# A change to a kernel

A Trainium2 kernel in Tile. Each change is traced through the code before it is run; then its result is given, and at the end why.

## The inputs

From the reference program:

~~~python
D_MODEL = 1024
BATCH = 1
SEQ = 1024
DEPTH = 1
HEAD_DIM = 64
DIL_PAIRS = ((128, 1), (512, 4), (2048, 16))
N_DIL_GROUPS = len(DIL_PAIRS)
HEADS_PER_DIL_GROUP = 4
N_DIL_HEADS = N_DIL_GROUPS * HEADS_PER_DIL_GROUP
DIL_WIDTH = N_DIL_HEADS * HEAD_DIM
DIL_OUT_WIDTH = HEADS_PER_DIL_GROUP * HEAD_DIM
N_FOX_HEADS = 8
FOX_WIDTH = N_FOX_HEADS * HEAD_DIM
FOX_BLOCK = 128
N_BRANCHES = 2
D_FF = -(-8 * D_MODEL // (3 * 256)) * 256
RMS_EPS = 1e-6
NEG_INF = -1e30
ATTN_SCALE = HEAD_DIM ** -0.5
IN_COLS = 3 * DIL_WIDTH + 3 * FOX_WIDTH + N_FOX_HEADS + N_BRANCHES * D_MODEL
kernel_name = 'hybrid_dilated_fox_gated_block'
_drawn_inputs = setup_inputs
def setup_inputs(seed: int = 0) -> dict:
    key = jax.random.key(seed)
    ks = jax.random.split(key, 13)
    f32 = jnp.float32
    def dense(k, shape, fan_in, gain=1.0):
        return jax.random.normal(k, shape, f32) * (gain * fan_in ** -0.5)
    return {
        'x': jax.random.normal(ks[0], (BATCH, SEQ, D_MODEL), f32),
        'norm_mix_g': 1.0 + 0.01 * jax.random.normal(ks[1], (DEPTH, D_MODEL), f32),
        'w_in': dense(ks[2], (DEPTH, D_MODEL, IN_COLS), D_MODEL),
        'b_fgt': jax.random.uniform(ks[3], (DEPTH, N_FOX_HEADS), f32, 1.0, 4.0),
        'b_gate': 0.01 * jax.random.normal(ks[4], (DEPTH, N_BRANCHES * D_MODEL), f32),
        'w_dil_out': dense(ks[5], (DEPTH, DIL_OUT_WIDTH, D_MODEL), DIL_OUT_WIDTH),
        'w_fox_out': dense(ks[6], (DEPTH, FOX_WIDTH, D_MODEL), FOX_WIDTH),
        'w_out': dense(ks[7], (DEPTH, D_MODEL, D_MODEL), D_MODEL),
        'norm_ffn_g': 1.0 + 0.01 * jax.random.normal(ks[8], (DEPTH, D_MODEL), f32),
        'w_ffn_in': dense(ks[9], (DEPTH, D_MODEL, 2 * D_FF), D_MODEL),
        'w_ffn_down': dense(ks[10], (DEPTH, D_FF, D_MODEL), D_FF),
        'norm_final_g': 1.0 + 0.01 * jax.random.normal(ks[11], (D_MODEL,), f32),
    }
def setup_inputs(seed=0):
    import zlib
    import numpy as np
    out = dict(_drawn_inputs(seed))
    spreads = {}
    factors = {'norm_mix_g': 8.0, 'b_gate': 30.178, 'norm_ffn_g': 34.111, 'norm_final_g': 31.996}
    for name, (base, spread) in spreads.items():
        noise = np.random.default_rng([zlib.crc32(name.encode()), seed]).standard_normal(out[name].shape)
        drawn = base * np.exp(spread * noise) if base else spread * noise
        out[name] = __import__('jax').numpy.asarray(drawn.astype(out[name].dtype))
    for name, factor in factors.items():
        out[name] = (out[name] * factor).astype(out[name].dtype)
    return out
~~~

## The kernel

This version passes the check below. Parts that the changes do not touch are left out, as marked.

~~~python
from contextlib import ExitStack
import concourse.bass as bass
import concourse.tile as tile
from concourse import bass_isa, mybir
from concourse.masks import make_identity
from concourse._compat import with_exitstack
F32 = mybir.dt.float32
F32R = mybir.dt.float32r
I32 = mybir.dt.int32
AF = mybir.ActivationFunctionType
ALU = mybir.AluOpType
PSUM = bass.MemoryType.PSUM
P = 128
D = 1024
S = 1024
KT = D // P
NT = S // P
HALF = 512
DH = 64
SCALE = DH ** -0.5
EPS = 1e-6
DIL_W = 768
FOX_W = 512
# ... lines 24 to 26 left out
DFF = 2816
NFF = DFF // P
NEG = -1e30
BIG = 1e33
SLOPES = [2.0 ** (-8.0 * k / 12.0) for k in range(1, 13)]
class Pair:
    def __init__(self, hi, lo):
        self.hi, self.lo = hi, lo
    def __getitem__(self, idx):
        return Pair(self.hi[idx], self.lo[idx])
# ... lines 37 to 53 left out
):
# ... lines 55 to 57 left out
    def pool_of(name, bufs, side="left"):
        return tc.tile_pool(name=name, bufs=bufs, side=side, reuse_waits="tile")
    wpool = ctx.enter_context(tc.tile_pool(name="wpool", bufs=2))
    cpool = ctx.enter_context(tc.tile_pool(name="cpool", bufs=1))
    small = ctx.enter_context(tc.tile_pool(name="small", bufs=4))
    right = ctx.enter_context(tc.tile_pool(name="right", bufs=1, side="right")).tile([P, 152], F32, name="right")
# ... lines 64 to 69 left out
    psd = ctx.enter_context(tc.tile_pool(name="psd", bufs=6, space=PSUM))
    psf = ctx.enter_context(tc.tile_pool(name="psf", bufs=2, space=PSUM))
    dpool = ctx.enter_context(tc.tile_pool(name="dpool", bufs=1, space=bass.MemoryType.DRAM))
    o_dram = dpool.tile([6, P, S], F32, name="o_dram")
    uid = [0]
    def nm(s):
        uid[0] += 1
        return f"{s}_{uid[0]}"
    def pd():
        return psd.tile([P, HALF], F32, tag="d", name=nm("pd"))
    def split(hi, lo, src):
        last_hi[0] = nc.scalar.activation(out=hi, in_=src, func=AF.Copy)
        last_lo[0] = nc.vector.tensor_tensor(out=lo, in0=src, in1=hi.bitcast(F32), op=ALU.subtract)
        return last_lo[0]
    def mm3(psum, w, m, start, stop):
        nc.tensor.matmul(psum, w.hi, m.hi, start=start, stop=False)
        nc.tensor.matmul(psum, w.hi, m.lo, start=False, stop=False)
        last_mm[0] = nc.tensor.matmul(psum, w.lo, m.hi, start=False, stop=stop)
    last_mm, last_hi, last_lo, last_sq = [None], [None], [None], [None]
    last_w, s12_hi = [None], [None]
    def load_w(src, kt, n, tag="w", bufs=2, pool=None, chunk=None, rpool=None, rbufs=2, shared=0, between=None):
        pool = pool or wpool
        row = -(-n // P) * P
        hi = pool.tile([P, kt, row], F32R, tag=tag + "h", name=nm("wh"), bufs=bufs)
        lo = pool.tile([P, kt, row], F32R, tag=tag + "l", name=nm("wl"), bufs=bufs)
        chunk = chunk or n
        for c0 in range(0, n, chunk):
            cs = slice(c0, min(n, c0 + chunk))
            own = rpool and c0 >= shared
            raw = (rpool if own else wpool).tile([P, kt, cs.stop - c0], F32, tag="wr", name=nm("wr"),
                                                 bufs=rbufs if own else 2)
            last_w[0] = nc.sync.dma_start(out=raw[:], in_=src[:, cs].rearrange("(k p) c -> p k c", p=P))
            if between and 0 < c0 <= 2 * chunk:
                between(c0 // chunk)
            with tc.issue_after((last_hi, last_sq)[c0 // chunk - 1][0].ins) if between and 0 < c0 <= 2 * chunk \
                    else ExitStack():
                split(hi[:, :, cs], lo[:, :, cs], raw[:])
        return Pair(hi, lo)
    nc.scalar.preload_act_table_set("natural_log_exp_and_others")
    ident = cpool.tile([P, P], F32, name="ident")
    make_identity(nc, ident[:])
    ones = cpool.tile([P, P], F32, name="ones")
    epst = cpool.tile([P, 1], F32, name="epst")
    nc.gpsimd.memset(epst[:], EPS)
    def load_gain(pool, g):
        t = pool.tile([P, D], F32, tag="gain", name=nm("gain"), bufs=1)
        nc.scalar.dma_start(out=t[:], in_=g.broadcast_to([P, D]))
        return t
    def rstd(ss, by_sqrt):
        def tiny(n):
            return small.tile([P, 1], F32, tag=n, name=nm(n))
# ... lines 121 to 137 left out
    def norm_transpose(xt, gain, hT, col, pool, by_sqrt, bufs=2, also=None):
        hn = pool.tile([P, D], F32, tag="hn", name=nm("hn"), bufs=bufs)
        ss = small.tile([P, 1], F32, tag="ss", name=nm("ss"))
        last_sq[0] = nc.scalar.activation(out=hn[:], in_=xt, func=AF.Square, accum_out=ss[:])
        r = rstd(ss, by_sqrt)
        nc.vector.scalar_tensor_tensor(out=hn[:], in0=xt, scalar=r[:, 0:1], in1=gain[:],
                                       op0=ALU.mult, op1=ALU.mult)
        for k0 in range(0, KT, 4):
            pt = psf.tile([P, HALF], F32, tag="f", name=nm("pt"))
            for k in range(4):
                turned = nc.tensor.transpose(pt[:, k * P:(k + 1) * P], hn[:, (k0 + k) * P:(k0 + k + 1) * P],
                                             ident[:])
            transposes.append(turned.ins)
            p4 = pt[:].rearrange("p (k t) -> p k t", k=4)
            split(hT.hi[:, k0:k0 + 4, col:col + P], hT.lo[:, k0:k0 + 4, col:col + P], p4)
            if also:
                nc.scalar.activation(out=also[k0 // 4][:, :, col:col + P], in_=p4, func=AF.Copy)
    def projT1(w, h2, evac, hh, behind={}):
        pt = pd()
        for k in range(KT):
            with tc.issue_after(behind[k]) if k in behind else ExitStack():
                mm3(pt[:], w[:, k], h2[hh][:, k], k == 0, k == KT - 1)
        evac(hh, pt)
    def projT(w, h2, evac, kt=KT):
        pt = [pd(), pd()]
        for k in range(kt):
            for hh in range(2):
                m = h2[hh][:, k]
                nc.tensor.matmul(pt[hh][:], w.hi[:, k], m.hi, start=(k == 0), stop=False)
                nc.tensor.matmul(pt[hh][:], w.hi[:, k], m.lo, start=False, stop=False)
            for hh in range(2):
                m = h2[hh][:, k]
                nc.tensor.matmul(pt[hh][:], w.lo[:, k], m.hi, start=False, stop=(k == kt - 1))
        for hh in range(2):
            evac(hh, pt[hh])
    hT_t = hpool.tile([P, 2, KT, S], F32R, name="hT_t")
    hT_all = Pair(hT_t[:, 0], hT_t[:, 1])
    hT = [hT_all[:, :, hh * HALF:(hh + 1) * HALF] for hh in range(2)]
    g_dram = dpool.tile([2 * KT, P, S], F32, name="g_dram")
    fqk_dram = dpool.tile([2, 4, 2, P, S], F32, name="fqk_dram")
    vf_dram = dpool.tile([NT, P, FOX_W], F32, name="vf_dram")
    dqk_dram = dpool.tile([2, 3, 2, P, S], F32, name="dqk_dram")
    vd_dram = dpool.tile([3, NT, P, 256], F32, name="vd_dram")
    STR = ((1, 4, 8), (1, 8, 8))
    def view(t, r):
        return t.rearrange("p (i r) -> p r i", r=r)
    def residues(d, r, hh):
        n = HALF // r
        return d.rearrange("p (r i) -> p r i", r=r)[:, :, hh * n:(hh + 1) * n]
    def ahead(pool, c0, dst, dl=1, sc=1.0):
        pf = [psf.tile([P, HALF], F32, tag="f", name=nm("pf")) for _ in range(2)]
        w = load_w(w_in[:, c0:c0 + P], KT, P)
        for hh in range(2):
            for k in range(KT):
                mm3(pf[hh][:], w[:, k], hT[hh][:, k], k == 0, k == KT - 1)
        n = HALF // dl
        for hh in range(2):
            st = pool.tile([P, dl, n], F32, tag="fst", name=nm("fst"), bufs=2)
            nc.scalar.activation(out=st[:], in_=view(pf[hh][:], dl), func=AF.Copy, scale=sc)
            nc.scalar.dma_start(out=residues(dst, dl, hh), in_=st[:])
    def dil_cols(u, g, a):
        return a * DIL_W + g * 256 + u * P
    TWOS = [[(0, g, a) for g in range(2)] for a in range(2)] + [[(0, 2, a), (1, 0, a)] for a in range(2)]
    TWOS.append([(1, g, 0) for g in (1, 2)])
    BESIDE = [(1, g, 1) for g in (1, 2)]
    B11, B21 = hT[0][:, :4], hT[0][:, 4:]
    B12, B22 = hT[1][:, :4], hT[1][:, 4:]
    def raw_w(src, pool=None):
        t = (pool or wpool).tile([P, KT, P], F32, tag="wr", name=nm("wr"), bufs=2)
        last_w[0] = nc.sync.dma_start(out=t[:], in_=src.rearrange("(k p) c -> p k c", p=P))
        return t
    def pair_of(raw):
        w = Pair(*[wpool.tile([P, KT, P], F32R, tag="w" + n, name=nm("w" + n), bufs=2) for n in "hl"])
        split(w.hi[:], w.lo[:], raw)
        return w
    def reserve(pool, *places):
        for tag, shape, dtype, bufs in places:
            for _ in range(bufs):
                pool.tile([P] + shape, dtype, tag=tag, name=nm(tag), bufs=bufs)
    def left_side(pool, rg, ru, bufs, a22_bufs=2, first=False):
        def pair(k, tag, bufs):
            return Pair(*[pool.tile([P, k, P], F32R, tag=tag + n, name=nm("w" + n), bufs=bufs) for n in "hl"])
        def fill(w, raw):
            split(w.hi[:], w.lo[:], raw)
            return w
        g1, g2, u1, u2 = rg[:, :4], rg[:, 4:], ru[:, :4], ru[:, 4:]
        S34, A22 = pair(KT, "s34", 1), pair(4, "a22", a22_bufs)
        with tc.issue_after(s12_hi[0].ins) if s12_hi[0] else ExitStack():
            A1 = pair_of(rg[:])
        s12 = pool.tile([P, KT, P], F32, tag="s", name=nm("s12"), bufs=2)
# ... lines 228 to 231 left out
        s34 = pool.tile([P, KT, P], F32, tag="s", name=nm("s34"), bufs=2)
        nc.gpsimd.tensor_tensor(out=s34[:, :4], in0=g1, in1=u1, op=ALU.subtract)
        nc.gpsimd.tensor_tensor(out=s34[:, 4:], in0=g2, in1=s12[:, 4:], op=ALU.subtract)
        with tc.issue_after(s12_hi[0].ins) if first else ExitStack():
            return A1, S12, fill(S34, s34[:]), fill(A22, u2)
    def prod(bank, a, b, first=False):
        for k in range(4):
            w, m = a[:, k], b[:, k]
            for n, (p, q) in enumerate(((w.hi, m.hi), (w.hi, m.lo), (w.lo, m.hi))):
                last_mm[0] = nc.tensor.matmul(bank[:], p, q, start=first and k == 0 and n == 0,
                                              stop=k == 3 and n == 2, skip_group_check=True)
    def projections(pool, T, c, dst, dls, sc, hl=False, first=False):
        T1, T2, T3, T4 = T
        def put(i, hh, op):
            st = pool.tile([P, dls[i], HALF // dls[i]], F32, tag="qo", name=nm("qo"), bufs=4)
            op(st[:], dls[i])
            if hl:
                flat = st[:].rearrange("p r i -> p (r i)")
                hi = pool.tile([P, HALF], F32R, tag="qh", name=nm("qh"), bufs=2)
                split(hi[:], flat, flat)
                d = dst[i][:, :, hh * HALF:(hh + 1) * HALF]
                nc.scalar.dma_start(out=d[0], in_=hi[:].bitcast(F32))
                nc.gpsimd.dma_start(out=d[1], in_=flat)
            else:
                nc.gpsimd.dma_start(out=residues(dst[i], dls[i], hh), in_=st[:])
        cc, v2, v3 = [pool.tile([P, HALF], F32, tag=n, name=nm(n), bufs=1) for n in ("cc", "v2", "v3")]
        A1, S12, S34, A22 = left_side(pool, *[raw_w(w_in[:, c0:c0 + P]) for c0 in c], 1, 2, first)
        b1, b2, b3 = pd(), pd(), pd()
        def copy(out, bank, r=1):
            nc.scalar.activation(out=out, in_=view(bank[:], r), func=AF.Copy, scale=sc)
        def join(out, bank, other, r=1):
            p, q = view(bank[:], r), view(other[:], r)
            if sc == 1.0:
                nc.vector.tensor_tensor(out=out, in0=p, in1=q, op=ALU.add)
            else:
                nc.vector.scalar_tensor_tensor(out=out, in0=p, scalar=sc, in1=q, op0=ALU.mult, op1=ALU.add)
        flat = view(cc[:], 1), view(v2[:], 1), view(v3[:], 1)
        prod(b1, A1[:, :4], B11, True)
        with tc.issue_after(s12_hi[0].ins) if first else ExitStack():
            copy(flat[0], b1)
        prod(b2, S12[:, 4:], T2, True)
        join(flat[1], b2, cc)
        prod(b1, A1[:, 4:], B21)
        put(0, 0, lambda o, r: copy(o, b1, r))
        prod(b2, S34[:, :4], T3)
        join(flat[2], b2, cc)
        prod(b3, S12[:, :4], T1, True)
        put(1, 1, lambda o, r: join(o, b3, v3, r))
        prod(b2, A22, T4)
        put(1, 0, lambda o, r: join(o, b2, cc, r))
        prod(b3, S34[:, 4:], B22)
        put(0, 1, lambda o, r: join(o, b3, v2, r))
    LAG = 3
    merge_order = []
# ... lines 286 to 288 left out
    def finish(pool, po, den, o):
        dn = pool.tile([P, HALF], F32, tag="den", name=nm("den"), bufs=1)
        rn = pool.tile([P, HALF], F32, tag="rc", name=nm("rc"), bufs=1)
        nc.scalar.activation(out=rn[:], in_=den[:], func=AF.Ln)
        nc.scalar.activation(out=rn[:], in_=rn[:], func=AF.Exp, scale=-1.0)
        nc.vector.tensor_tensor(out=dn[:], in0=den[:], in1=rn[:], op=ALU.mult)
        nc.vector.scalar_tensor_tensor(out=dn[:], in0=dn[:], scalar=2.0, in1=rn[:],
                                       op0=ALU.subtract, op1=ALU.mult)
        nc.vector.scalar_tensor_tensor(out=o, in0=po[:], scalar=-1.0, in1=dn[:],
                                       op0=ALU.mult, op1=ALU.mult)
    def turns(ops):
        done = []
        for two in zip(*ops[::-1]):
            for o, a, b in two:
                def mm():
                    return nc.tensor.matmul(o, a, b, start=True, stop=True)
                if len(done) < 2:
                    done.append(mm())
                else:
                    with tc.issue_after(done[0].ins), tc.issue_after(done[1].ins):
                        mm()
    lf = cpool.tile([P, NT, 8], F32, name="lf")
    negc = cpool.tile([P, NT, 8], F32, name="negc")
    w0_ctx = pool_of("w0", 1, side="right")
    w0pool = w0_ctx.__enter__()
    def load_wv(w, cols):
        for c0, n, at in cols:
            raw = wpool.tile([P, KT, n], F32, tag="wr" if n == P else "wf", name=nm("wr"), bufs=2 if n == P else 1)
            nc.sync.dma_start(out=raw[:], in_=w_in[:, c0:c0 + n].rearrange("(k p) c -> p k c", p=P))
            last = split(w.hi[:, :, at:at + n], w.lo[:, :, at:at + n], raw[:])
        return last
    with pool_of("foxv", 2) as vpool:
        xts = []
        def load_x():
            i = len(xts)
            if i < NT:
                xts.append(vpool.tile([P, D], F32, tag="xt", name=nm("xt"), bufs=4))
                nc.sync.dma_start(out=xts[i][:], in_=x[i * P:(i + 1) * P, :])
        load_x()
        gain1 = vpool.tile([P, D], F32, tag="gain", name=nm("gain"), bufs=1)
# ... lines 329 to 331 left out
        bg = cpool.tile([P, 16], F32, name="bg")
        bf = cpool.tile([P, 8], F32, name="bf")
# ... lines 334 to 337 left out
        def dummies(n):
            for i in range(n):
                nc.tensor.matmul(warm[:, :P], ones[:], ones[:], start=True, stop=True)
        def first_tokens(n):
            if n == 1:
                load_x()
                norm_transpose(xts[0][:], gain1, hT[0], 0, vpool, False)
                dummies(6)
            else:
                with tc.issue_after(last_hi[0].ins):
                    norm_transpose(xts[1][:], gain1, hT[0], P, vpool, False)
        dummies(20)
        wv = load_w(w_in[:, FOX0 + 2 * FOX_W:FGT0], KT, FOX_W, tag="wv", bufs=1, pool=vpool,
                    chunk=P, rpool=vpool, rbufs=3, shared=2 * P, between=first_tokens)
        def values(i):
            hh, c = divmod(i * P, HALF)
            st = vpool.tile([P, FOX_W], F32, tag="vst", name=nm("vst"), bufs=2)
            n = 256 if i < 2 else FOX_W
            for c0 in range(0, FOX_W, n):
                pv = pd()
                for k in range(KT):
                    mm3(pv[:, :n], hT[hh][:, k, c:c + P], wv[:, k, c0:c0 + n], k == 0, k == KT - 1)
                nc.vector.tensor_copy(st[:, c0:c0 + n], pv[:, :n])
            nc.gpsimd.dma_start(out=vf_dram[i], in_=st[:])
        for i in range(NT):
            load_x()
            hh, c = divmod(i * P, HALF)
            if i > 1:
                norm_transpose(xts[i][:], gain1, hT[hh], c, vpool, False)
            if i == NT - 3:
                w0 = Pair(*[w0pool.tile([P, KT, 264], F32R, name=nm("w0"), bufs=1) for _ in range(2)])
                with tc.issue_after(last_hi[0].ins):
                    load_wv(w0, [(2 * DIL_W, 128, 0), (2 * DIL_W + 128, 128, 128), (FGT0, 8, 256)])
            if i > 0:
# ... lines 372 to 375 left out
    def place(n, name, dtype=F32R):
        return tpool.tile([P, 2 * S], dtype, tag=f"T{n}", name=name, bufs=1)
    T = [Pair(*[place(2 * n + i, nm("tT"))[:].rearrange("p (k c) -> p k c", k=4) for i in range(2)]) for n in range(4)]
    T1, T2, T3, T4 = T
    def form(k0):
        ks = slice(k0, k0 + 2)
        f1, f2, f3, f4 = [wpool.tile([P, 2, HALF], F32, tag=t, name=nm("f"), bufs=2)
                          for t in ("wh", "wh", "wl", "wl")]
        def vec(out, p, q, op=ALU.subtract):
            nc.vector.tensor_tensor(out=out[:], in0=p[:], in1=q[:], op=op)
        def back(out, b):
            vec(out, b.hi[:, ks].bitcast(F32), b.lo[:, ks].bitcast(F32), ALU.add)
        def keep(t, f):
            split(t.hi[:, ks], t.lo[:, ks], f[:])
# ... lines 390 to 401 left out
    def decay():
        tmp = psf.tile([P, HALF], F32, tag="f", name=nm("decay"))
        u, t1 = tmp[:, :64], tmp[:, 64:128]
        tot = wpool.tile([P, NT, 8], F32, tag="wf", name=nm("wf"), bufs=1)[:]
# ... lines 406 to 420 left out
    def sums(tot, z):
        pc = pd()
        with tc.issue_after(last_mm[0].ins):
            nc.tensor.matmul(pc[:, 0:64], upto, z, start=True, stop=True)
            nc.tensor.matmul(pc[:, 64:128], ones[:], z, start=True, stop=True)
        nc.vector.tensor_copy(tot, pc[:, 64:128].rearrange("p (a b) -> p a b", a=NT))
        for i in range(1, NT - 1):
# ... lines 428 to 433 left out
    with pool_of("dilv", 1) as vpool:
        sts = [vpool.tile([P, 512], F32, name=nm("vst"), bufs=1) for _ in range(2)]
        w12 = Pair(*[vpool.tile([P, KT, 512], F32R, name=nm("wv"), bufs=1) for _ in range(2)])
        last = load_wv(w12, [(2 * DIL_W + 256 + i * P, P, i * P) for i in range(4)])
        for g0, w, n in ((0, w0, 264), (1, w12, 512)):
            if g0:
                chain = decay()
            for tt in range(NT):
                pv = pd()
                for k in range(KT):
                    mm3(pv[:, :n], hT_all[:, k, tt * P:(tt + 1) * P], w[:, k, :n], k == 0, k == KT - 1)
                if g0 and tt == NT - 2:
                    sums(*chain)
                st = sts[tt % 2]
# ... lines 448 to 452 left out
                else:
                    nc.scalar.dma_start(out=vd_dram[1:3, tt].rearrange("g p c -> p g c"),
                                        in_=st[:].rearrange("p (g c) -> p g c", g=2))
        with tc.issue_after(last.ins):
            form(0)
            form(2)
    w0_ctx.__exit__(None, None, None)
    with pool_of("proj", 1) as upool:
        reserve(upool, ("qh", [HALF], F32R, 2), *[("a22" + n, [4, P], F32R, 2) for n in "hl"],
                *[(t, [HALF], F32, 1) for t in ("cc", "v2", "v3")], ("qo", [HALF], F32, 4),
                *[("s34" + n, [KT, P], F32R, 1) for n in "hl"], ("pad", [HALF], F32, 1))
        for pr in range(0, 4, 2):
            for a in range(2):
                c0 = FOX0 + a * FOX_W + pr * P
                projections(upool, T, (c0, c0 + P), [fqk_dram[a, pr + i] for i in range(2)], (1, 1),
                            (SCALE, 1.0)[a], True, pr + a == 0)
        for two in TWOS:
            projections(upool, T, [dil_cols(*t) for t in two], [dqk_dram[t] for t in two],
                        [STR[a][g] for u, g, a in two], (SCALE, 1.0)[two[0][2]])
    def quarter(t, i, n=S):
        return t[:, i * n:(i + 1) * n]
# ... lines 474 to 477 left out
    def maxima(b):
        return [quarter(mx, 2 * b + e, HALF) for e in range(2)]
    f_ctx = pool_of("beside", 1, "right")
    fpool = f_ctx.__enter__()
    with pool_of("attention", 1) as apool:
        R0 = apool.tile([P, 256], F32, name="R0", bufs=1)
        R1 = apool.tile([P, 2, 256], F32, name="R1", bufs=1)
        R2 = apool.tile([P, P], F32, name="R2", bufs=1)
# ... lines 486 to 508 left out
        def fox_qk(pr):
            eng = nc.gpsimd if pr == 0 else nc.scalar
            def low(e):
                eng.dma_start(out=ql[e][:DH].bitcast(F32), in_=fqk_dram[0, pr, 1, half[e], :])
            for e in range(2):
                q, k = [fqk_dram[a, pr, :, half[e], :] for a in range(2)]
                for to, src in ((kx, k), (qx, (q[0], q[0]))):
                    for i in range(2):
                        eng.dma_start(out=to[e][half[i]].bitcast(F32), in_=src[i])
                if pr:
                    low(e)
# ... lines 520 to 522 left out
        def fox_scores(pool, h, b):
# ... lines 524 to 527 left out
            L = pool.tile([P, off[nj]], F32, tag=f"L{b}", name=nm("L"), bufs=2)
            Mx = maxima(b)[e]
            for j in range(nj):
# ... lines 531 to 533 left out
                kj = kx[e][:, j * P:(j + 1) * P]
                nc.tensor.matmul(pt[:, HALF - n:], kj, qx[e][:, qs], start=True, stop=False)
                nc.tensor.matmul(pt[:, HALF - n:], kj, ql[e][:, qs], start=False, stop=True)
                Lj = L[:, off[j]:off[j + 1]]
                c0 = HALF - width[j]
# ... lines 539 to 551 left out
        def fox_exp(sc, b):
# ... lines 553 to 567 left out
            for j in range(1, nj):
                c0 = HALF - width[j]
                if j == 1 and c0:
                    nc.vector.tensor_copy(Mx[:, :c0], L[:, :c0])
                prev = L[:, c0:HALF] if j == 1 else Mx[:, c0:]
                nc.vector.tensor_tensor(out=Mx[:, c0:], in0=prev, in1=L[:, off[j]:off[j + 1]], op=ALU.add)
        def fox_values(pool, scs, pr, b):
# ... lines 575 to 578 left out
            for j in range(nj - 1, -1, -1):
                for e in (1, 0):
                    L, _, width, off = scs[e]
                    nc.tensor.matmul(po[half[e], HALF - width[j]:], vf[j // 4][:, j % 4, pr, e], L[:, off[j]:off[j + 1]],
                                     start=(j == nj - 1), stop=(j == 0), skip_group_check=True)
            for e in (1, 0):
                nc.tensor.matmul(den[half[e], :], ones[:, :64], scs[e][1], start=True, stop=True)
            o = pool.tile([P, HALF], F32, tag="o", name=nm("o"), bufs=2)
            finish(pool, po, den, o[:])
# ... lines 588 to 603 left out
        for u, g, a in BESIDE:
            ahead(fpool, dil_cols(u, g, a), dqk_dram[u, g, a], STR[a][g], (SCALE, 1.0)[a])
        vd, last_pv = [None, None, None], [None]
        def load_vd(g):
            src = vd_dram[g].rearrange("t p c -> p t c") if g == 0 else \
                vd_dram[g].rearrange("t p c -> (t p) c").rearrange("(i r) c -> i r c", r=8)
            nc.gpsimd.dma_start(out=vd[g].rearrange("p t a b d -> p t (a b d)"), in_=src)
        def dil_qk(u):
            qk = [[None, None] for _ in range(3)]
            for g in range(3):
                for a in range(2):
                    qk[g][a] = (kx, qx, ql)[g][a].bitcast(F32).rearrange("p (r i) -> p r i", r=STR[a][g])
                    nc.scalar.dma_start(out=qk[g][a].rearrange("p r i -> p (r i)"), in_=dqk_dram[u, g, a])
            return qk
        def dil_scores(pool, qk, u, b, between=None):
            L0, L2, L1 = [ring[n][2 * b:2 * b + 2] for n in ("L0", "L2", "L1")]
            Mx = maxima(b)
            def rows(g, a, e):
                return qk[g][a][half[e]]
            for jj in range(2):
                pts = [pd(), pd()]
                ms = [P if j < NT - 1 else 64 for j in range(4 * jj, 4 * jj + 4)]
                turns([[(pts[e][:, i * P:i * P + m], rows(0, 1, e)[:, 0, j * P:(j + 1) * P],
                         rows(0, 0, e)[:, 0, j * P + b:j * P + 2 * m:2])
                        for i, (j, m) in enumerate(zip(range(4 * jj, NT), ms))] for e in range(2)])
                for e in range(2):
                    for a, m, w in ((0, 4, P),) if jj == 0 else ((0, 3, P), (3, 1, 64)):
                        nc.vector.scalar_tensor_tensor(
                            out=L0[e][:, 4 * jj + a:4 * jj + a + m, :w], scalar=-SLOPES[2 * u + e],
                            in0=R0[:, b:2 * w:2].unsqueeze(1).broadcast_to([P, m, w]),
                            in1=pts[e][:, a * P:a * P + m * w].rearrange("p (a c) -> p a c", a=m),
                            op0=ALU.mult, op1=ALU.add)
            if between:
                between()
            pts = [pd(), pd()]
            turns([[(pts[e][:, i * P:(i + 1) * P], rows(2, 1, e)[:, b + 2 * i], rows(2, 0, e)[:, b + 2 * i])
                    for i in range(4)] for e in range(2)])
            for e in range(2):
                nc.vector.scalar_tensor_tensor(
                    out=L2[e][:], in0=R2[:].unsqueeze(1).broadcast_to([P, 4, P]), scalar=-SLOPES[8 + 2 * u + e],
                    in1=pts[e][:].rearrange("p (a c) -> p a c", a=4), op0=ALU.mult, op1=ALU.add)
            for r2 in range(2):
                r = b + 2 * r2
                pts = [pd(), pd()]
                turns([[(pts[e][:, kb * 256:kb * 256 + 256], rows(1, 1, e)[:, r + 4 * kb], rows(1, 0, e)[:, r])
                        for kb in range(2)] for e in range(2)])
                for e in range(2):
                    nc.vector.scalar_tensor_tensor(
                        out=L1[e][:, r2], in0=R1[:], scalar=-4.0 * SLOPES[4 + 2 * u + e],
                        in1=pts[e][:].rearrange("p (k i) -> p k i", k=2), op0=ALU.mult, op1=ALU.add)
            scs = list(zip(L0, L1, L2, Mx))
            for sc in scs:
# ... lines 656 to 658 left out
        def by_query(Mx):
            return (Mx.rearrange("p (a c) -> p a c", a=NT), Mx.rearrange("p (i r) -> p r i", r=2),
                    Mx.rearrange("p (m c) -> p c m", c=4))
        def over_keys(sc, op):
            L0, L1, L2, Mx = sc
            M0, M1, M2 = by_query(Mx)
            nc.vector.tensor_copy(M0[:, 0], L0[:, 0, :64])
            nc.vector.tensor_tensor(out=M0[:, 1:], in0=L0[:, 1:, :64], in1=L0[:, :NT - 1, 64:], op=op)
            nc.vector.tensor_tensor(out=M2, in0=M2, in1=L2[:], op=op)
            for kb in range(2):
                nc.vector.tensor_tensor(out=M1, in0=M1, in1=L1[:, :, kb], op=op)
# ... lines 670 to 683 left out
        def dil_values(pool, scs, u, b):
# ... lines 685 to 688 left out
            for e in (1, 0):
# ... lines 690 to 694 left out
                for j in range(NT):
                    m = P if j < NT - 1 else 64
                    one.append((p0[:, j * 64:j * 64 + m], 0, j, L0[:, j, :m]))
                todo.append(one)
            n = len(todo[0])
            for i in range(n):
                for e, one in zip((1, 0), todo):
                    dst, g, tt, src = one[i]
                    last_pv[0] = nc.tensor.matmul(dst, vd[g][:, tt, u, e], src, start=(i == 0), stop=(i == n - 1),
                                                  skip_group_check=True)
            def normalise():
                den = pd()
                for e in (1, 0):
                    nc.tensor.matmul(den[half[e], :], ones[:, :64], scs[e][3], start=True, stop=True)
                o = pool.tile([P, HALF], F32, tag="o", name=nm("o"), bufs=2)
                finish(pool, po, den, o[:])
                nc.gpsimd.dma_start(out=o_dram[u, :, b * HALF:(b + 1) * HALF], in_=o[:])
            return normalise
        ring = {"L0": [apool.tile([P, NT, P], F32, tag="L0", name=nm("L0"), bufs=2) for _ in range(2)],
                "L1": [quarter(dl1, i).rearrange("p (a b c) -> p a b c", a=2, b=2) for i in range(2)],
                "L2": [quarter(dl2, i, HALF).rearrange("p (a b) -> p a b", a=4) for i in range(4)]}
        def over():
            return apool.tile([P, 3 * S], F32, tag="L1", name=nm("over"), bufs=2)
# ... lines 718 to 739 left out
    for i, (br, dt) in enumerate(merge_order):
        n = br * KT + dt
        with tc.issue_after(last_pv[0].ins) if i == 2 * KT - 1 else ExitStack():
            ahead(fpool, GATE0 + n * P, g_dram[n])
    with pool_of("gates", 2) as mpool:
        def land():
            return mpool.tile([P, S], F32, tag="land", name=nm("land"), bufs=4)
        ohl = {}
        def load_o(br, c0, n):
            o = Pair(mpool.tile([P, n, S], F32R, name=nm("oh"), bufs=1),
                     mpool.tile([P, n, S], F32R, name=nm("ol"), bufs=1))
            for c in range(n):
                raw = land()
                nc.gpsimd.dma_start(out=raw[:], in_=o_dram[c0 + c])
                if br == 0:
                    split(*[t[:, c].rearrange("p (i b) -> p b i", b=2) for t in (o.hi, o.lo)],
                          raw[:].rearrange("p (b i) -> p b i", b=2))
                else:
                    split(o.hi[:, c], o.lo[:, c], raw[:])
            ohl[br] = o
        def merge(br, dt):
# ... lines 761 to 764 left out
            if br == 1:
                ms[dt] = mpool.tile([P, S], F32, tag="m", name=nm("m"), bufs=LAG + 2)
            def evac(hh, pt):
                hs = slice(hh * HALF, (hh + 1) * HALF)
                m, g = ms[dt][:, hs], gt[:, hs]
                if br == 1:
                    nc.vector.tensor_tensor(out=m, in0=pt[:], in1=g, op=ALU.mult)
                else:
                    nc.vector.tensor_tensor(out=g, in0=pt[:], in1=g, op=ALU.mult)
                    nc.vector.tensor_tensor(out=m, in0=m, in1=g, op=ALU.add)
                    split(hT[hh].hi[:, dt], hT[hh].lo[:, dt], m)
            wsrc, kt = ((w_dil_out, 2), (w_fox_out, 4))[br]
            w = load_w(wsrc[:, dt * P:(dt + 1) * P], kt, P)
            projT(w, [ohl[br][:, :, hh * HALF:(hh + 1) * HALF] for hh in range(2)], evac, kt)
        load_o(1, 2, 4)
        ms = {}
        for n, (br, dt) in enumerate(merge_order):
            merge(br, dt)
            if n == 0:
                load_o(0, 0, 2)
    f_ctx.__exit__(None, None, None)
    TWO_ROWS = [(j, j + 1) for j in range(2, NFF - 4, 2)]
    left_dram = dpool.tile([len(TWO_ROWS), 7, P, HALF], F32, name="left_dram")
    right_dram = dpool.tile([len(TWO_ROWS), 4, P, HALF], F32, name="right_dram")
    def rows_of(d):
        return d.rearrange("n p c -> p n c")
    x1_dram = dpool.tile([NT, P, D], F32, name="x1_dram")
    k_ctx = pool_of("keep", 1, side="right")
    f1 = k_ctx.__enter__().tile([P, 4, HALF], F32, name="f1")
    x_ctx = pool_of("xpool", 1, side="right")
    xpool = x_ctx.__enter__()
    f3 = xpool.tile([P, 4, HALF], F32, name="f3")
    x1 = {n: xpool.tile([P, 2, D], F32, name=nm("x1")) for n in (3, 0, 1, 2)}
    f2, f4 = [x1[n][:].rearrange("p t (k c) -> p (t k) c", k=2) for n in range(2)]
    blocks = [(f1[:], f3[:]), (f2, f4)]
    def x_rows(n):
        last_w[0] = nc.sync.dma_start(out=x1[n][:], in_=x[2 * n * P:2 * (n + 1) * P, :].rearrange("(t p) d -> p t d", p=P))
    with pool_of("wout", 2) as mpool:
        gain2 = load_gain(mpool, norm_ffn_g)
        def right_side(n):
            r = mpool.tile([P, 2, 2, HALF], F32, tag="r", name=nm("r"), bufs=3)
            j = TWO_ROWS[n][0]
            last_w[0] = nc.sync.dma_start(out=r[:].rearrange("p n b c -> p n (b c)"),
                              in_=w_ffn_down[j * P:(j + 2) * P, :].rearrange("(n p) c -> p n c", p=P))
            b11, b12, b21, b22 = [r[:, i, b] for i in range(2) for b in range(2)]
            for out, p, q in ((b11, b12, b11), (b12, b22, b12), (b22, b22, b11), (b21, b22, b21)):
                nc.gpsimd.tensor_tensor(out=out, in0=p, in1=q, op=ALU.subtract)
            nc.gpsimd.dma_start(out=rows_of(right_dram[n]), in_=r[:].rearrange("p n b c -> p (n b) c"))
        def sides(a, b):
            for n in range(a, b):
                with tc.issue_after(last_w[0].ins):
                    right_side(n)
        for c0 in range(0, D, HALF):
            ws = []
            def load_out(k):
                src = w_out[k * P:(k + 2) * P, c0:c0 + HALF]
                ws.append(load_w(src, 2, HALF) if k < 4 else load_w(src, 2, HALF, tag="wo", pool=mpool))
            for hh in range(2):
                pts = [pd() for _ in range(4)]
                def mms(t, k):
                    mm3(pts[t][:], hT[hh][:, k, t * P:(t + 1) * P], ws[k // 2][:, k % 2], k == 0, k == KT - 1)
                def take(t):
                    xt = x1[2 * hh + t // 2][:, t % 2]
                    xs = xt[:, c0:c0 + HALF]
                    nc.vector.tensor_tensor(out=xs, in0=pts[t][:], in1=xs, op=ALU.add)
                    if c0 > 0:
                        nc.scalar.dma_start(out=x1_dram[4 * hh + t], in_=xt)
                        norm_transpose(xt, gain2, hT[hh], t * P, mpool, True, 4, blocks[hh])
                if hh == 0 and c0 == 0:
                    for k in range(KT):
                        if k % 2 == 0:
                            load_out(k)
                            if k < 6:
                                with tc.issue_after(last_w[0].ins):
                                    x_rows(k // 2)
                        for t in range(4):
                            mms(t, k)
                    sides(0, 3)
                    with tc.issue_after(last_w[0].ins):
                        x_rows(3)
                    for t in range(4):
                        take(t)
                    continue
                if hh == 0:
                    for k in range(0, KT, 2):
                        load_out(k)
                        if k == 2:
                            sides(3, 5)
                    sides(5, len(TWO_ROWS))
                for t in range(4):
                    for k in range(KT):
                        with tc.issue_after(last_mm[0].ins) if k == 0 else ExitStack():
                            mms(t, k)
                    take(t)
    a_dram = dpool.tile([NFF, P, S], F32, name="a_dram")
    t_ctx = pool_of("comb", 1)
    tT = t_ctx.__enter__().tile([P, 2, 3, 4, HALF], F32R, name="tT")
    T2, T3, T4 = [Pair(tT[:, 0, i], tT[:, 1, i]) for i in range(3)]
    T1 = B12
    def from_bank(out, bank, other, op=ALU.add):
        return nc.vector.tensor_tensor(out=out, in0=bank[:], in1=other[:], op=op)
    PLAIN = 2
    def raws(j):
        return [raw_w(w_ffn_in[:, c:c + P], (wpool, rpool)[j % 2]) for c in (j * P, DFF + j * P)]
    with pool_of("first", 2) as fpool:
        reserve(fpool, ("pad", [3 * S], F32, 1))
        def weight(c):
            return load_w(w_ffn_in[:, c:c + P], KT, P)
        def plain(j, wg):
            a = fpool.tile([P, S], F32, tag="a", name=nm("a"), bufs=2)
            sg = [a[:, hh * HALF:(hh + 1) * HALF] for hh in range(2)]
            def evac_g(hh, pt):
                nc.scalar.activation(out=sg[hh], in_=pt[:], func=AF.Sigmoid)
                nc.vector.tensor_tensor(out=sg[hh], in0=pt[:], in1=sg[hh], op=ALU.mult)
            def evac_u(hh, pt):
                nc.vector.tensor_tensor(out=sg[hh], in0=pt[:], in1=sg[hh], op=ALU.mult)
            wu = weight(DFF + j * P)
            if j == PLAIN - 1:
                odd = raws(PLAIN + 1)
            if j == 0:
                for hh in range(2):
                    projT1(wg, hT, evac_g, hh, dict(zip((2, 4, 6, 7), transposes[-6:-2])) if hh == 0 else {})
                    projT1(wu, hT, evac_u, hh, dict(zip((2, 4), transposes[-2:])) if hh == 0 else {})
            else:
                projT(wg, hT, evac_g)
                projT(wu, hT, evac_u)
            if j < PLAIN - 1:
                nc.sync.dma_start(out=a_dram[j], in_=a[:])
                return None
            with tc.issue_after(last_w[0].ins):
                nc.sync.dma_start(out=a_dram[j], in_=a[:])
            return odd
        def vec(out, p, q):
            return nc.vector.tensor_tensor(out=out, in0=p, in1=q, op=ALU.subtract)
        plain(0, weight(0))
        vec(f1[:], f2, f1[:])
        vec(f2, f4, f2)
        split(T3.hi, T3.lo, f2)
        vec(f4, f4, f1[:])
        wg = weight((PLAIN - 1) * P)
        with tc.issue_after(last_hi[0].ins), tc.issue_after(last_lo[0].ins):
            split(T2.hi, T2.lo, f4)
            vec(f3[:], f3[:], f4)
        split(T4.hi, T4.lo, f3[:])
        x_ctx.__exit__(None, None, None)
        r_ctx = pool_of("odd", 2, side="right")
        rpool = r_ctx.__enter__()
        odd = plain(PLAIN - 1, wg)
        split(T1.hi, T1.lo, f1[:])
    with pool_of("up", 1) as fpool:
        reserve(fpool, ("s", [KT, P], F32, 2), *[("s34" + n, [KT, P], F32R, 1) for n in "hl"],
                *[("a22" + n, [4, P], F32R, 1) for n in "hl"],
                *[(n, [HALF], F32, 1) for n in ("c1", "v2", "v3", "sg1")], ("a", [S], F32, 2))
        def tmp(n):
            return fpool.tile([P, HALF], F32, tag=n, name=nm(n), bufs=1)
        def up(j, todo, half):
            A1, S12, S34, A22 = left_side(fpool, *(odd if j == PLAIN + 1 else raws(j)), 2, 1)
            b1, b2, b3 = pd(), pd(), psf.tile([P, HALF], F32, tag="f", name=nm("pf"))
            a = fpool.tile([P, S], F32, tag="a", name=nm("a"), bufs=2)
            a1, a2 = a[:, :HALF], a[:, HALF:]
            c1, v2, v3, sg1 = [tmp(n) for n in ("c1", "v2", "v3", "sg1")]
            prod(b1, A1[:, :4], B11, True)
            with tc.issue_after(s12_hi[0].ins) if j == PLAIN else ExitStack():
                nc.scalar.activation(out=c1[:], in_=b1[:], func=AF.Copy)
            prod(b2, S12[:, 4:], T2, True)
            vi = from_bank(v2[:], b2, c1)
            if todo:
                with tc.issue_after(vi.ins):
                    left_rows(*todo, 1)
            prod(b1, A1[:, 4:], B21)
            nc.scalar.activation(out=sg1[:], in_=b1[:], func=AF.Sigmoid)
            gi = from_bank(sg1[:], b1, sg1, ALU.mult)
            if todo:
                with tc.issue_after(gi.ins):
                    left_rows(*todo, 2)
            prod(b2, S34[:, :4], T3)
            from_bank(v3[:], b2, c1)
            prod(b3, S12[:, :4], T1, True)
            ai = from_bank(a2, b3, v3)
            if half:
                with tc.issue_after(ai.ins):
                    left_rows(None, half, None, 0)
            prod(b2, A22, T4)
            from_bank(a1, b2, c1)
            nc.gpsimd.tensor_tensor(out=a1, in0=a1, in1=sg1[:], op=ALU.mult)
            prod(b3, S34[:, 4:], B22)
            gt2, sg2 = tmp("v3"), tmp("sg1")
            from_bank(gt2[:], b3, v2)
            nc.scalar.activation(out=sg2[:], in_=gt2[:], func=AF.Sigmoid)
            nc.gpsimd.tensor_tensor(out=sg2[:], in0=gt2[:], in1=sg2[:], op=ALU.mult)
            nc.gpsimd.tensor_tensor(out=a2, in0=a2, in1=sg2[:], op=ALU.mult)
            return a[:].rearrange("p (b c) -> p b c", b=2)
        def left_rows(n, p, q, part):
            if part == 0:
                ops = [(2, p[:, 0], p[:, 1], ALU.subtract)]
            elif part == 1:
                ops = [(0, p[:, 1], q[:, 1], ALU.add)]
            else:
                ops = [(1, f1[:, 0], p[:, 0], ALU.subtract), (3, q[:, 0], f1[:, 1], ALU.subtract)]
            for i, x_, y_, op in ops:
                nc.vector.tensor_tensor(out=f1[:, i], in0=x_, in1=y_, op=op)
            if part == 2:
                nc.gpsimd.dma_start(out=rows_of(left_dram[n, 3:7]), in_=f1[:])
        todo, one = None, None
        for j in range(PLAIN, NFF):
            n, second = divmod(j - 2, 2)
            a = up(j, todo, one if second and n < len(TWO_ROWS) else None)
            todo = None
            if n >= len(TWO_ROWS):
# ... lines 974 to 984 left out
    with pool_of("down", 1) as fpool, pool_of("early", 1, side="right") as epool:
        def rows(pool, *ts):
            for t in ts:
                acc[t] = pool.tile([P, D], F32, tag=f"acc{t}", name=nm("acc"), bufs=1)
        acc = [None] * NT
        rows(epool, 0, 1)
        rows(fpool, 2, 3, 4, 5)
        reserve(fpool, *[("o" + n, [2, HALF], F32R, 12) for n in "hl"], ("os", [2, HALF], F32, 2),
                ("xf", [D], F32, 3), ("gain", [D], F32, 1))
        rows(fpool, 6, 7)
        reserve(fpool, ("or", [2, HALF], F32, 5))
        fpool.tile([P, 2, HALF], F32, tag="or", name=nm("raw"), bufs=5)
        def operand(raw):
            w = Pair(*[fpool.tile([P, 2, HALF], F32R, tag="o" + n, name=nm("o" + n), bufs=12) for n in "hl"])
            split(w.hi[:], w.lo[:], raw)
            return w
        turn = [0]
        def raw_rows():
            places = [(epool, "oe", 2)] * 2 + [(fpool, "os", 2)] * 2 + [(fpool, "or", 5)] * 5
            pool, tag, bufs = places[turn[0] % 9]
            turn[0] += 1
            return pool.tile([P, 2, HALF], F32, tag=tag, name=nm("raw"), bufs=bufs)
        def whole(j):
            both = []
            for src in (a_dram[j], w_ffn_down[j * P:(j + 1) * P, :]):
                if j == 0:
                    both.append(load_w(src, 1, D)[:, 0])
                    continue
                raw = raw_rows()[:].rearrange("p b c -> p (b c)")
                nc.sync.dma_start(out=raw, in_=src)
                w = operand(raw.rearrange("p (b c) -> p b c", b=2))
                both.append(Pair(*[t[:].rearrange("p b c -> p (b c)") for t in (w.hi, w.lo)]))
            return both
        def plain_rows(js, evac):
            both = [whole(j) for j in js]
            for t in range(NT):
                for ch in range(2):
                    pt = pd()
                    for n, (a, w) in enumerate(both):
                        mm3(pt[:], a[:, t * P:(t + 1) * P], w[:, ch * HALF:(ch + 1) * HALF],
                            n == 0, n == len(both) - 1)
                    evac(t, ch, acc[t][:, ch * HALF:(ch + 1) * HALF], pt)
        emptied = [[], []]
        def first_rows(t, ch, out, pt):
            if ch == 0:
                emptied[0].append(nc.scalar.activation(out=out, in_=pt[:], func=AF.Copy))
            else:
                emptied[1].append(nc.vector.tensor_copy(out, pt[:]))
        last_add = [None]
        def add(out, bank, op=ALU.add):
            return nc.vector.tensor_tensor(out=out, in0=out, in1=bank[:], op=op)
        plain_rows([0], first_rows)
        last_xr = [None]
        def residual(t):
            xr = fpool.tile([P, D], F32, tag="xf", name=nm("xr"), bufs=3)
            last_xr[0] = nc.gpsimd.dma_start(out=xr[:], in_=x1_dram[t])
            nc.vector.tensor_tensor(out=acc[t][:], in0=acc[t][:], in1=xr[:], op=ALU.add)
        def product(left, right, banks, each=None):
            new = banks is None
            banks = banks or [pd() for _ in range(NT // 2)]
            last = len(TWO_ROWS) - 1
            for n, two in enumerate(TWO_ROWS):
                raw = raw_rows()
                nc.sync.dma_start(out=raw[:, 0], in_=left_dram[n, left])
                if isinstance(right, tuple):
                    j, b = two[right[0]], right[1]
                    src = w_ffn_down[j * P:(j + 1) * P, b * HALF:(b + 1) * HALF]
                else:
                    src = right_dram[n, right]
                nc.sync.dma_start(out=raw[:, 1], in_=src)
                after = [q[min(2 * n + 1, NT - 1)].ins for q in emptied]
                if n >= 3 and last_add[0]:
                    after[1] = last_add[0].ins
                with tc.issue_after(after[0]), tc.issue_after(after[1]):
                    w = operand(raw[:])
                for t, bank in enumerate(banks):
                    l, r = w[:, 0, t * P:(t + 1) * P], w[:, 1]
                    for i, (p, q) in enumerate(((l.hi, r.hi), (l.hi, r.lo), (l.lo, r.hi))):
                        nc.tensor.matmul(bank[:], p, q, start=new and n == 0 and i == 0, stop=n == last and i == 2,
                                         skip_group_check=True)
                if each:
                    each(n)
            return banks
        def into(banks, *blocks, op=ALU.add):
            for t, bank in enumerate(banks):
                for th, ch in blocks:
                    last_add[0] = add(acc[th * NT // 2 + t][:, ch * HALF:(ch + 1) * HALF], bank, op)
        A11, A12, A22, S1, S2, S3, S4 = range(7)
# ... lines 1073 to 1084 left out
        gainf = fpool.tile([P, D], F32, tag="gain", name=nm("gain"), bufs=1)
        with tc.issue_after(last_xr[0].ins):
            nc.gpsimd.dma_start(out=gainf[:], in_=norm_final_g.unsqueeze(0).broadcast_to([P, D]))
        parts = {}
        def last_rows(t, ch, out, pt):
            add(out, pt)
            if ch == 0:
                parts["xf"] = fpool.tile([P, D], F32, tag="xf", name=nm("xf"), bufs=3)
            xf = parts["xf"]
            sq = parts[ch] = small.tile([P, 1], F32, tag="sq", name=nm("sq"))
# ... lines 1095 to 1097 left out
            ss = small.tile([P, 1], F32, tag="ss", name=nm("ss"))
            nc.vector.tensor_tensor(out=ss[:], in0=parts[0][:], in1=parts[1][:], op=ALU.add)
            nc.vector.tensor_tensor(out=xf[:], in0=acc[t][:], in1=gainf[:], op=ALU.mult)
            r = rstd(ss, True)
            for c in range(2):
                cs = slice(c * HALF, (c + 1) * HALF)
# ... lines 1104 to 1109 left out
        def out_rows(t):
            return out[t * P:(t + 1) * P, :]
        plain_rows([1, *range(NFF - 4, NFF)], last_rows)
_INS = ['x', 'norm_mix_g', 'w_in', 'b_fgt', 'b_gate', 'w_dil_out', 'w_fox_out', 'w_out',
        'norm_ffn_g', 'w_ffn_in', 'w_ffn_down', 'norm_final_g']
_OUTS = [((1, 1024, 1024), 'float32')]
def kernel(**inputs):
# ... lines 1117 to 1123 left out
    for name in _INS:
        a = _np.ascontiguousarray(inputs[name])
        arrays[f"in_{name}_dram"] = a
        args.append(nc.dram_tensor(f"in_{name}_dram", a.shape, _mybir.dt.from_np(a.dtype), kind="ExternalInput").ap())
    for i, (shape, dtype) in enumerate(_OUTS):
        dt = _mybir.dt.from_np(_np.dtype(dtype))
        args.append(nc.dram_tensor(f"out_{i}_dram", shape, dt, kind="ExternalOutput").ap())
    with _tile.TileContext(nc, schedule_with_timeline_sim=True) as tc:
        layer_kernel(tc, *args)
    r = _run(nc, [arrays], core_ids=[0])
# ... lines 1134 to 1136 left out
~~~

## The check

Each version is built for the chip and then run in the instruction-level simulator with its race detector on. The run must end, and the outputs must be finite and agree with the reference within bounds. A version can fail by a data race, a semaphore race, a deadlock, NaN or inf, wrong values, a read of memory that it has not written, or a refusal by the build. The simulator fills memory that was never written with NaN and refuses most reads of bytes that still belong to an earlier tile. Tile gives a tile its slot at its first write; tiles of one tag take their slots in the order in which the code first writes them, while other ready work may be reordered; a deadlock over slots is found when the kernel is built.

## Change 1, to the kernel above

~~~diff
--- before.py
+++ after.py
@@ -814,11 +814,13 @@
             for n in range(a, b):
                 with tc.issue_after(last_w[0].ins):
                     right_side(n)
+        left = []
         for c0 in range(0, D, HALF):
             ws = []
             def load_out(k):
                 src = w_out[k * P:(k + 2) * P, c0:c0 + HALF]
-                ws.append(load_w(src, 2, HALF) if k < 4 else load_w(src, 2, HALF, tag="wo", pool=mpool))
+                ws.append(load_w(src, 2, HALF) if k < 4 else
+                          load_w(src, 2, HALF, tag="wo", pool=mpool, rpool=mpool if c0 else None))
             for hh in range(2):
                 pts = [pd() for _ in range(4)]
                 def mms(t, k):
@@ -829,7 +831,7 @@
                     nc.vector.tensor_tensor(out=xs, in0=pts[t][:], in1=xs, op=ALU.add)
                     if c0 > 0:
                         nc.scalar.dma_start(out=x1_dram[4 * hh + t], in_=xt)
-                        norm_transpose(xt, gain2, hT[hh], t * P, mpool, True, 4, blocks[hh])
+                        norm_transpose(xt, gain2, hT[hh], t * P, mpool, True, 2, blocks[hh])
                 if hh == 0 and c0 == 0:
                     for k in range(KT):
                         if k % 2 == 0:
@@ -851,11 +853,16 @@
                         if k == 2:
                             sides(3, 5)
                     sides(5, len(TWO_ROWS))
+                    with tc.issue_after(last_lo[0].ins):
+                        left[0](3)
                 for t in range(4):
                     for k in range(KT):
                         with tc.issue_after(last_mm[0].ins) if k == 0 else ExitStack():
                             mms(t, k)
-                    take(t)
+                    if c0 == 0 and t == 3:
+                        left.append(take)
+                    else:
+                        take(t)
     a_dram = dpool.tile([NFF, P, S], F32, name="a_dram")
     t_ctx = pool_of("comb", 1)
     tT = t_ctx.__enter__().tile([P, 2, 3, 4, HALF], F32R, name="tT")
@@ -912,9 +919,9 @@
         odd = plain(PLAIN - 1, wg)
         split(T1.hi, T1.lo, f1[:])
     with pool_of("up", 1) as fpool:
-        reserve(fpool, ("s", [KT, P], F32, 2), *[("s34" + n, [KT, P], F32R, 1) for n in "hl"],
-                *[("a22" + n, [4, P], F32R, 1) for n in "hl"],
-                *[(n, [HALF], F32, 1) for n in ("c1", "v2", "v3", "sg1")], ("a", [S], F32, 2))
+        reserve(fpool, ("s", [KT, P], F32, 2), *[(n, [HALF], F32, 1) for n in ("c1", "v2")], ("a", [S], F32, 2),
+                *[("s34" + n, [KT, P], F32R, 1) for n in "hl"], *[("a22" + n, [4, P], F32R, 1) for n in "hl"],
+                *[(n, [HALF], F32, 1) for n in ("v3", "sg1")])
         def tmp(n):
             return fpool.tile([P, HALF], F32, tag=n, name=nm(n), bufs=1)
         def up(j, todo, half):
~~~

### Trace

1. Hunks in order.
 - `left = []` is added before the `c0` loop.
 - `load_out` passes `rpool=mpool if c0 else None` for `k >= 4`. This touches tag "wr" in pool "wout", raw tile shape [128, 2, 512] F32, `rbufs=2`.
 - `norm_transpose(..., 4, ...)` becomes `2`: tag "hn" in "wout", [128, 1024] F32.
 - In the `hh == 0`, `c0 = 512` block, `left[0](3)` is called under `issue_after(last_lo[0].ins)`. This touches PSUM tag "d" and `x1`, and possibly `hT`.
 - In the t loop, for `c0 == 0` and `t == 3`, `take` is appended to `left` instead of being called.
 - The `reserve` list of "up" is reordered: tags s, c1, v2, a, s34h/l, a22h/l, v3, sg1.

2. The "wr" tiles. In `load_w`, `own = rpool and c0 >= shared` is evaluated with `load_w`'s own local `c0` (0) and `shared = 0`. So for `k = 4` and `k = 6` of the second column half, raw comes from `mpool` with `bufs=2`; for `k = 0` and `k = 2` it stays in `wpool`. Each raw is 2 * 512 * 4 = 4096 bytes per partition, so the new tag costs 8192. The DMA `out=raw[:]` writes it before `split` reads it. `mpool` has no other tag "wr": its tags are gain, r, hn, woh, wol. Does the name `c0` inside `load_out` mean the outer column? Yes: `load_out` runs while the outer loop still holds that value, so the first pass gives None and the second gives `mpool`. Nothing goes wrong here.

3. The "hn" tiles. One is 1024 * 4 = 4096 bytes, and two fewer save 8192, which cancels the new tag exactly. The space of "wout" is therefore unchanged. Each hn is written by the Square activation, rewritten by `scalar_tensor_tensor`, and read by eight transposes. With two slots the third hn waits for the first one's transposes. Beside their hn, those need `psf` banks and `ident`, and the bank evacuations come from `split` and the `also` copy of the same call, so no cycle is visible. The part of `rstd` that is left out is not needed for this.

4. The `reserve` reorder in "up". Before: s 2, s34h/l, a22h/l, c1, v2, v3, sg1, a 2. After: the same tags, shapes, dtypes and counts in another order. The sum is the same and only placement may move. `tmp`, `left_side` and `a` still ask for the same tags and shapes. Semaphores are Tile's, so a moved address only changes which earlier tile's release is waited for.

5. The deferred `take`. These lines of its body are unchanged:
 `xt = x1[2 * hh + t // 2][:, t % 2]`
 `xs = xt[:, c0:c0 + HALF]`
 `nc.vector.tensor_tensor(out=xs, in0=pts[t][:], in1=xs, op=ALU.add)`
 The names `hh`, `c0` and `pts` are neither parameters nor defaults. They are variables of the enclosing kernel function, and Python `for` loops open no new scope. Which values do they have when `left[0](3)` runs?

6. Running the loops.
 - `c0 = 0`, `hh = 0`: the special branch computes, then `take(0..3)` run at once and `continue` follows. Nothing is appended.
 - `c0 = 0`, `hh = 1`: `pts` becomes four fresh tiles, call them B0 to B3. `mms` fills them, `take(0..2)` run, and at `t = 3` the function is appended. B3 has its result, unread.
 - `c0 = 512`, `hh = 0`: `pts = [pd() for _ in range(4)]` rebinds `pts` to C0 to C3, before the `if hh == 0:` block. New `mms` and `take` objects are made, but the old one in `left[0]` reads the same cells. Then `load_out` and `sides` run, and `left[0](3)` is called.
 So the call sees `hh = 0`, `c0 = 512`, `pts[3] = C3`. The intended values were `hh = 1`, `c0 = 0`, `B3`.

7. Could something have frozen the old values? A default argument such as `pts=pts` would, but the definition is `def take(t):` and the diff does not alter it; the second hunk shows only the body's last lines and changes the 4 to 2. Could C3 have been written already? Its only writer is `mms(3, k)`, in the `for t in range(4)` loop after this call. The tile was just requested by `pd()`, and Tile gives it a slot only at its first write. So the vector add takes as input a PSUM tile that no instruction has written by that point in program order, and the dependency tracking has no writer to wait for. This does not close.

8. Consequences beyond that read. The call adds C3 into `x1[1][:, 1, 512:]`, the wrong token and column block. Because `c0 > 0`, it stores that row to `x1_dram[3]` and runs `norm_transpose` into `hT[0]` columns 384 to 511, which the following `mms(3, k)` of the same half read as merge activations. At `t = 3` of that half, `take(3)` runs again. B3 is never added, so `x1[3][:, 1, :512]` keeps plain x. Even if the read were tolerated, the values would be wrong in many output rows.

9. Does a slot problem come first? Tag "d" has 6 slots. B3 has no reader in this version, so nothing needs it beyond its last matmul. `issue_after(last_lo[0].ins)` points to an earlier subtraction on the vector engine, which is fine as an order edge. Had `take` reached B3, the hold on one of six banks would have left five. The printed lines do not show exactly how the builder treats a read of a tile without a slot, whether by refusal or by a later simulator stop. In either case the cause is the unwritten tile.

10. Weighing. The two storage changes balance at 8192 bytes each and the reserve order is neutral. The certain fault on every schedule is the late-bound closure: `left[0](3)` reads `pts[3]` of the new half before any matmul writes it. Wrong values (step 8) would only come after. The forecast is a read of unwritten memory, with a build refusal or wrong values as the less likely labels.

Verdict before the run: it reads memory that it has not written, or goes out of bounds (chance of passing: 3 in 100).

### Result

The version read memory that it had not written, or went out of bounds.

~~~text
RuntimeError: Attempt to read data for psum tensor pd_874_6286 (id: 312) accessed memory that's potentially conflicting with
  - pd_868_6181 (line 79, id: 306)
~~~

## Trying a fix

Steps 6 and 7 found it. `B0` to `B3` and `C0` to `C3` are named consecutively, so if `pd_874` is `C3`, six tiles later than `pd_868`, the latter is `B1` in the same slot. Line 79 is the return in `pd`. `take` must keep its values from definition time.

~~~diff
--- before.py
+++ after.py
@@ -826,5 +826,5 @@
                 def mms(t, k):
                     mm3(pts[t][:], hT[hh][:, k, t * P:(t + 1) * P], ws[k // 2][:, k % 2], k == 0, k == KT - 1)
-                def take(t):
+                def take(t, hh=hh, c0=c0, pts=pts):
                     xt = x1[2 * hh + t // 2][:, t % 2]
                     xs = xt[:, c0:c0 + HALF]
~~~

The defaults fix hh = 1, c0 = 0 and B3, so the deferred add reads a written bank and updates x1[3] without storing or normalising it. B3 holds one of six banks while C0 to C3 take four. The weight splits it waits for need no C tile, so no cycle shows. Storage in wout balances at 8192 bytes; the left-out lines and the moved places in up leave a small risk. Chance of passing: 90 in 100.

The patched version passed the check.

The run confirms that binding `hh`, `c0` and `pts` cures the fault in the simulator; the patched version was not run on a chip. It adds no order and gives up no part of the change: the deferred drain, the `mpool` raws and the reordered reserve all stay. No run tested the last two alone. `mms` reads `pts`, `hh` and `ws` in the same late way but is called only within its own iteration, so it needs no mending.

## Why change 1 failed

A nested Python function reads the free names of its enclosing function when it is called, and a `for` loop makes no new scope. Before the change every `take(t)` ran inside its own iteration, ahead of the next rebinding of `pts`, `hh` or `c0`, and that protected the same lines. A chip would be harmed too (not run): the code adds an unrelated bank into `x1`, stores that row to `x1_dram[3]`, and never adds the product in `B3`.

The trace in hindsight. The forecast was right. Steps 5 to 7 decided it. Step 9 left open whether a build refusal or a later stop would come; the result settles it as a refused read of bytes that conflict with an earlier tile. Its count of banks, five left beside a held B3, agrees with the pass of the patched version. The balance of 8192 bytes in step 3 holds on a recount, and that step set aside the left-out part of `rstd`.

To carry over. When a change stores a nested Python function to call in a later loop trip, list every free name it reads and check whether the loop rebinds it before the call, above all names that hold PSUM tiles.
